# A change to a kernel

A Trainium2 kernel in raw Bass. Each change is traced through the code before it is run; then its result is given, and at the end why.

## The inputs

From the reference program:

~~~python
D_MODEL = 1024
BATCH = 1
SEQ = 1024
DEPTH = 1
N_META = 16
GRID_W = 64
HEAD_DIM = 64
N_Q_HEADS = 8
N_KV_HEADS = 2
GQA_GROUP = N_Q_HEADS // N_KV_HEADS
ATTN_WIDTH = N_Q_HEADS * HEAD_DIM
KV_WIDTH = N_KV_HEADS * HEAD_DIM
FOURIER_GROUPS = 8
FOURIER_GROUP_DIM = 64
FOURIER_WIDTH = FOURIER_GROUPS * FOURIER_GROUP_DIM
MIX_WIDTH = FOURIER_WIDTH + ATTN_WIDTH
IN_WIDTH = 2 * FOURIER_WIDTH + ATTN_WIDTH + 2 * KV_WIDTH + ATTN_WIDTH
SPLIT_POINTS = (FOURIER_WIDTH, 2 * FOURIER_WIDTH, 2 * FOURIER_WIDTH + ATTN_WIDTH,
                2 * FOURIER_WIDTH + ATTN_WIDTH + KV_WIDTH,
                2 * FOURIER_WIDTH + ATTN_WIDTH + 2 * KV_WIDTH)
Q_BLOCK = 128
ROPE_THETA = 10000.0
AXIS_ROT_DIM = HEAD_DIM // 2
AXIS_N_FREQ = AXIS_ROT_DIM // 2
EPS = 1e-6
PLE_DIM = 256
D_MIX = D_MODEL
RET_HEADS = 4
RET_HEAD_DIM = 128
RET_WIDTH = RET_HEADS * RET_HEAD_DIM
RET_CHUNK = 128
MLA_HEADS = 8
MLA_NOPE_DIM = 64
MLA_ROPE_DIM = 32
MLA_V_DIM = 64
MLA_Q_LORA = 384
def setup_inputs(seed=0):
    out = dict(first_inputs(seed))
    for name, value in second_inputs(seed + 1).items():
        if name != "x":
            out[name + "_2"] = value
    return out
def setup_inputs(seed=0):
    import zlib
    import numpy as np
    out = dict(_drawn_inputs(seed))
    spreads = {}
    factors = {'b_fmix': 3.725,
     'q_norm_g': 8.0,
     'k_norm_g': 8.0,
     'mla_q_norm_2': 7.703,
     'mla_kv_norm_2': 5.123,
     'ple_norm_2': 3.581,
     'b_ple_gate_2': 8.0,
     'ret_gn_w_2': 8.0}
    for name, (base, spread) in spreads.items():
        noise = np.random.default_rng([zlib.crc32(name.encode()), seed]).standard_normal(out[name].shape)
        drawn = base * np.exp(spread * noise) if base else spread * noise
        out[name] = __import__('jax').numpy.asarray(drawn.astype(out[name].dtype))
    for name, factor in factors.items():
        out[name] = (out[name] * factor).astype(out[name].dtype)
    return out
~~~

## The kernel

This version passes the check below. Parts that the changes do not touch are left out, as marked.

~~~python
from contextlib import ExitStack
import numpy as np
import concourse.bass as bass
from concourse import mybir
F32 = mybir.dt.float32
F32R = mybir.dt.float32r
BF16 = mybir.dt.bfloat16
I32 = mybir.dt.int32
ALU = mybir.AluOpType
ACT = mybir.ActivationFunctionType
AX = mybir.AxisListType
P = 128
# ... lines 13 to 16 left out
KT = D // P
# ... lines 18 to 26 left out
RH = 4
MH_ = 8
MQK = 96
HALF = 512
NSLAB = 18 + 8 + 4 * RH + 6 + MH_ + 8 + 6 * (DFF // 256) + 2 + 8
LOADS = []
def _stage(first, count, times=1):
    at = len(LOADS)
# ... lines 35 to 37 left out
S_OUT1 = _stage(18, 8, 2)
S_RET = _stage(26, 4 * RH)
S_LORA = _stage(42, 6)
S_MLA = _stage(48, MH_)
S_OUT2 = _stage(56, 8, 2)
S_FFN = _stage(64, 4, 2)
_stage(68, 6 * (DFF // 256) - 4)
S_PLEP = _stage(130, 2)
S_PLEG = _stage(132, 8)
NLOAD = len(LOADS)
# ... lines 48 to 58 left out
        self.sem, self.step, self.value, self.at, self.counted = sem, step, 0, {}, False
    def up(self, *names):
        self.value += self.step
        for n in names:
            assert not self.counted or self.at[n] == self.value, n
            self.at[n] = self.value
        return self.sem, self.step
    def on(self, name):
        return self.sem, self.at[name] if self.counted else self.at.get(name, self.step)
# ... lines 68 to 70 left out
    def then_inc(self, sem, by):
        return self
    def wait_ge(self, sem, value):
        return self
# ... lines 75 to 78 left out
def two_block_kernel(nc, xT, pT, pos, slabs, cols, squares, rope1, dft, wf, cd, outT):
    with ExitStack() as ctx:
        base = 16512
        top = 207 * 1024
        def at(name, shape, dt, kb):
            size = int(np.prod(shape[1:])) * (2 if dt == BF16 else 4)
            assert int(kb * 1024) + size <= top, (name, kb, size)
            return nc.alloc_sbuf_tensor_at(name, shape, dt, offset=base + int(kb * 1024))
# ... lines 87 to 91 left out
        RAW = at("wraw", [P, 2, 1024], F32, 0)
        WH = [at(f"wh{j}", [P, 1024], F32R, 8 + 4 * j) for j in range(2)]
        WL = [at(f"wl{j}", [P, 1024], F32R, 16 + 4 * j) for j in range(2)]
        COLS = at("cols", [P, NCOL], F32, 24)
        SQC = at("sqc", [P, 4, P], F32, 24.5)
# ... lines 97 to 138 left out
        MH = at("mh", [P, KT, T], F32R, 27)
        ML = at("ml", [P, KT, T], F32R, 59)
        H = at("h", [P, KT, T], F32, 92)
# ... lines 142 to 149 left out
        N1 = [at(f"n1{j}", [P, T], F32, 199 + 4 * j) for j in range(2)]
# ... lines 151 to 175 left out
        LTH = at("lth", [P, 8, HALF], F32R, 108)
        LTL = at("ltl", [P, 8, HALF], F32R, 172)
# ... lines 178 to 181 left out
        MOT = at("mot", [P, HALF], F32, 200)
# ... lines 183 to 189 stand in the diff
        HBH = [at(f"hbh{j}", [P, 2, T], F32R, 124 + 16 * j) for j in range(2)]
# ... lines 191 to 202 left out
        PS = [ctx.enter_context(nc.psum_tensor(f"ps{n}", [P, 2, HALF], F32)) for n in "abcd"]
        A, B, C, Dp = range(4)
        MUL, ADD, SUB, MAX = ALU.mult, ALU.add, ALU.subtract, ALU.max
        psum = signal("psum_written")
        acted = signal("act_written")
        vec = signal("dve_written")
        pooled = signal("pool_written")
        raw = [signal(f"slab_landed{j}", 16) for j in range(2)]
# ... lines 211 to 217 left out
        def col(name, j=0, lo=0, hi=P):
            return COLS[lo:hi, COL[name] + j:COL[name] + j + 1]
        def halves(p):
            return [(PS[p][:, 0, :], 0, HALF), (PS[p][:, 1, :], HALF, HALF)]
# ... lines 222 to 228 left out
        def pieces(p, m):
# ... lines 230 to 241 stand in the diff
                        e.wait_ge(*hi(kt))
                    if pas == 1 and lo is not None:
                        e.wait_ge(*lo(kt))
                    for o, c0, cn in outs:
                        t = e.matmul(o, lhsT=lw, rhs=xx(kt, c0, cn), start=n == 0, stop=n == total - 1,
                                     skip_group_check=True)
                    n += 1
            t.then_inc(*(psum.up(name, ("used", s)) if used else psum.up(name)))
        def split(e, s):
            j = s % 2
            e.wait_ge(*raw[j].on(s))
            if s >= 2:
                e.wait_ge(*psum.on(("used", s - 2)))
            e.tensor_tensor(WH[j][:, :], RAW[:, j, :], ONE[:, 0:1].to_broadcast([P, 1024]), MUL
# ... lines 256 to 261 stand in the diff
                rows = P if c < 8 else META
                t = e.matmul(PS[pair][0:rows, bank, c * w:c * w + w], lhsT=tile[:, c * P:c * P + rows], rhs=rhs,
                             start=first and c == 0, stop=last, skip_group_check=True)
            t.then_inc(*psum.up(name))
        def token_root(e, pair, n, w, name, meta=False, off=0):
            o = 18 * off
            t = e.activation(TOK[:, o:o + 8 * w], PS[pair][:, 0, 0:8 * w], ACT.Sqrt, scale=1.0 / n, bias=col("eps"))
            if meta:
                m = slice(o + 8 * w, o + 9 * w)
                t = e.activation(TOK[0:META, m], PS[pair][0:META, 0, 8 * w:9 * w], ACT.Sqrt, scale=1.0 / n,
# ... lines 272 to 287 left out
        def spread(e, pair, rb, name, meta=None):
# ... lines 289 to 293 left out
        def place_all(e, pair, src, name, meta=None):
# ... lines 295 to 301 left out
        def half(x, h):
            return x[:, h * HALF:h * HALF + HALF]
        def mine4(x, h):
            return x[:, 4 * h:4 * h + 4]
        def half_sums(e, pair, tile, h, name, first=True, last=True):
# ... lines 307 to 322 left out
        def low_on_pool(m):
            return m in (2, 5)
        def xh(kt, c, n):
            return XH[:, kt, c:c + n]
        def xl(kt, c, n):
# ... lines 328 to 400 left out
        def pe_f_in(e):
            for j in range(4):
# ... lines 403 to 406 left out
                project(e, S_IN1 + j, full, xh, xl, thirds(*((A, C), (B, Dp))[j % 2]), ("f_in", j),
                        hi=lambda kt: acted.on(("x high", kt)), lo=x_low)
# ... lines 409 to 425 left out
        def act_head_norm(e, j):
            pair = norm_pair[j]
# ... lines 428 to 433 left out
        def pe_head_norm(e, j):
            pair = norm_pair[j]
# ... lines 436 to 445 left out
        def dve_turn(e, j):
# ... lines 447 to 454 left out
            for q4 in range(4):
                lo, src = 32 * q4, 32 * (q4 ^ 1)
# ... lines 457 to 462 left out
        def dve_head_norm(e, j):
            pair, out = norm_pair[j], K1 if j == 0 else Q1[:, j - 1, :]
# ... lines 465 to 878 left out
        def dve_angles(e, inv, pi, ang, kround, red, name):
# ... lines 880 to 883 left out
            e.tensor_scalar(kround, kround, MAGIC, None, SUB).then_inc(*vec.up((name, 2)))
# ... lines 885 to 900 left out
        def pe_out1(e):
            for n in range(16):
# ... lines 903 to 905 left out
                project(e, S_OUT1 + n, full, mh, ml, [(quarter(n), h * HALF, HALF)], ("out1", n),
                        hi=lambda kt: acted.on(("mix1", "high", kt, h)), lo=lambda kt: vec.on(("mix1", "low", kt, h)))
                if n == 8:
                    pe_h_sums(e, 0)
                if n == 9:
                    pe_h_spread(e, 0)
            for h in range(2):
                for j, (pair, name) in enumerate(((A, "rk"), (B, "rv"))):
# ... lines 914 to 923 stand in the diff
            half_sums(e, C, ACC1, h, ("h sums1", h))
            half_sums(e, Dp, ACC2, h, ("h sums2", h))
# ... lines 926 to 929 left out
        def act_out1(e):
            e.wait_ge(*vec.on(("gated", NG - 1)))
            for m in range(KT):
                load(e, f"h{m}", H[:, m, :], xT[m][:, 0:T])
            load(e, "pos", PI[:, :], pos.broadcast_to((P, T)))
            act_split_half(e, GT, 0, "mix1")
# ... lines 936 to 941 stand in the diff
                dst = half(ACC1, h) if m == 0 else half(RS1, n % 2)
                e.activation(dst, half(H[:, m, :], h), ACT.Square).then_inc(*acted.up(("h1 sq", n)))
# ... lines 944 to 949 left out
                        act_n2(e, m, 0)
# ... lines 951 to 959 stand in the diff
        def act_h_roots(e, h):
# ... lines 961 to 965 left out
        def act_n2(e, m, h):
            e.wait_ge(*vec.on(("n2", m, h)))
# ... lines 968 to 974 stand in the diff
            for n in range(16):
                h, m = divmod(n, 8)
# ... lines 977 to 982 stand in the diff
                if n == 3:
# ... lines 984 to 999 left out
                e.wait_ge(*acted.on(("h1 sq", n)))
                if m == 0:
                    e.tensor_scalar(half(ACC2, h), half(ACC1, h), GSQ[:, 0:1], None, MUL).then_inc(*vec.up(("acc1", n)))
                else:
                    e.wait_ge(*vec.on(("acc1", n - 1)))
# ... lines 1005 to 1017 stand in the diff
            r1, r12 = mine4(R1, h), mine4(R12, h)
# ... lines 1019 to 1028 left out
        def dve_n2(e, m, h):
            if m >= 2:
                e.wait_ge(*n2_low(m - 2, h))
            e.scalar_tensor_tensor(out=half(N1[m % 2], h), in0=half(H[:, m, :], h), scalar=GG[:, m:m + 1],
                                   in1=PS[Dp][:, h, :], op0=MUL, op1=MUL).then_inc(*vec.up(("n2", m, h)))
        def dve_n2_low(e, m, h):
            e.wait_ge(*acted.on(("n2 high", m, h)))
            e.tensor_tensor(half(ML[:, m, :], h), half(N1[m % 2], h), half(MH[:, m, :], h), SUB
                            ).then_inc(*vec.up(("n2 low", m, h)))
        def dve_hn(e, m, h):
# ... lines 1039 to 1050 stand in the diff
            return x[:, n * CH:n * CH + CH]
        def place(pair, n):
            return PS[pair][:, n // 4, (n % 4) * CH:(n % 4) * CH + CH]
        def chunks(x):
            return x.rearrange("p (n c) -> p n c", c=CH)
        def pe_retention(e, h):
            s = S_RET + 4 * h
            if h >= 1:
                e.wait_ge(*vec.on(("ret out", h - 1)))
                project(e, s, full, mh, ml, halves(A), ("rk", h))
                e.wait_ge(*vec.on(("rg", h - 1)))
                project(e, s + 1, full, mh, ml, halves(B), ("rv", h))
# ... lines 1063 to 1073 left out
            if h == 0:
                e.wait_ge(*vec.on(("n2", KT - 1, 1)))
# ... lines 1076 to 1102 left out
        def act_retention(e, h):
            e.wait_ge(*psum.on(("rk", h)))
            if h == 0:
                e.wait_ge(*vec.on(("n2 low", KT - 1, 1)))
# ... lines 1107 to 1117 stand in the diff
            if h == 0:
                e.wait_ge(*landed[f"spill{KT - 1}"].on("all"))
# ... lines 1120 to 1125 stand in the diff
            e.tensor_tensor(dst[0:64, :], RRAW[64:128, :], SIN2[64:128, :], MUL)
            e.tensor_tensor(dst[64:128, :], RRAW[0:64, :], SIN2[0:64, :], MUL).then_inc(*vec.up((name + " crossed", h)))
            e.wait_ge(*vec.on((name + " crossed", h)))
            e.tensor_tensor(dst[:, :], dst[:, :], RT1[:, :], ADD).then_inc(*vec.up((name, h)))
        def dve_retention(e, h):
            if h >= 1:
                e.wait_ge(*psum.on(("ret out", h - 1)))
            else:
# ... lines 1134 to 1146 stand in the diff
            e.tensor_tensor(chunks(RRAW[:, :]), chunks(RQ[:, :]), RX[:, h, :].unsqueeze(1).to_broadcast([P, NCH, CH]), MUL)
# ... lines 1148 to 1153 left out
            for n in range(NCH - 1):
                e.wait_ge(*vec.on(("state", h, n)))
                e.scalar_tensor_tensor(out=chunk(RV, n + 1), in0=chunk(RV, n), scalar=col("gch", h), in1=place(C, n),
                                       op0=MUL, op1=ADD
# ... lines 1158 to 1161 left out
        def pe_latents(e):
            for n in range(6):
# ... lines 1164 to 1182 left out
                if 1 <= n < 5:
                    e.wait_ge(*acted.on(("gn sq", n - 1)))
# ... lines 1185 to 1189 left out
                if n == 4:
                    e.wait_ge(*vec.on("q sq sum"))
                    e.wait_ge(*vec.on(("gn mean", 3)))
                    token_sums(e, C, LSQ[0], SQC[:, 1, 0:1], 1, "q sums")
            e.wait_ge(*vec.on("kv sq sum"))
            e.wait_ge(*vec.on(("gn scaled", 3)))
            token_sums(e, Dp, LSQ[3], SQC[:, 1, 0:1], 1, "kv sums")
# ... lines 1197 to 1200 left out
        def act_latents(e):
            e.wait_ge(*vec.on(("ret out", RH - 1)))
# ... lines 1203 to 1208 stand in the diff
                    e.activation(LSQ[n][:, :], both(p), ACT.Square).then_inc(*acted.up(("lora", n)))
                else:
                    e.activation(KRR[:, :], both(p), ACT.Copy).then_inc(*acted.up(("lora", n)))
                if n < 4:
                    e.wait_ge(*vec.on(("gn mean", n)))
                    if n >= 2:
                        e.wait_ge(*psum.on(("gn sums", n - 2)))
                    e.activation(GS[n % 2][:, :], MX[:, n, :], ACT.Square).then_inc(*acted.up(("gn sq", n)))
                if 1 <= n < 5:
                    e.wait_ge(*psum.on(("gn sums", n - 1)))
# ... lines 1219 to 1223 left out
                if n == 4:
                    e.wait_ge(*psum.on("q sums"))
                    token_root(e, C, 3 * P, 1, "q root", off=1)
            e.wait_ge(*psum.on("kv sums"))
# ... lines 1228 to 1233 left out
            for j in range(2):
                e.activation(QKS[j][2][64:96, :], KRR[64:96, :], ACT.Copy).then_inc(*acted.up(("kr high", j)))
            e.wait_ge(*vec.on("kr low"))
            load(e, "mask", CMF[:, :, :], squares[4:5].rearrange("n p c -> p n c"))
        def dve_head_mean(e, n):
            e.wait_ge(*psum.on(("gn mean", n)))
            e.tensor_tensor(MX[:, n, :], MX[:, n, :], both(C), SUB).then_inc(*vec.up(("gn mean", n)))
# ... lines 1241 to 1246 left out
                                   ).then_inc(*vec.up(("gn out", n)))
# ... lines 1248 to 1253 stand in the diff
                    dve_head_mean(e, n)
# ... lines 1255 to 1263 left out
                if n == 4:
                    e.wait_ge(*acted.on(("lora", 2)))
                    e.tensor_tensor(LSQ[0][:, :], LSQ[0][:, :], LSQ[1][:, :], ADD).then_inc(*vec.up("q sq two"))
                    e.wait_ge(*vec.on("q sq two"))
                    e.tensor_tensor(LSQ[0][:, :], LSQ[0][:, :], LSQ[2][:, :], ADD).then_inc(*vec.up("q sq sum"))
# ... lines 1269 to 1271 left out
            e.tensor_tensor(LSQ[3][:, :], LSQ[3][:, :], LSQ[4][:, :], ADD).then_inc(*vec.up("kv sq sum"))
            e.wait_ge(*acted.on("kv root"))
            token_reciprocal(e, 1, "kv rstd", off=2)
            e.wait_ge(*psum.on(("gn sums", 3)))
            for lo, cnt, name, pair, spr in ((0, 3, "mla_q", C, "q spread"), (3, 2, "mla_kv", Dp, "kv spread")):
                e.wait_ge(*psum.on(spr))
                for m in range(cnt + 1):
                    if m < cnt:
                        if lo + m >= 2:
                            e.wait_ge(*vec.on(("lat low", lo + m - 2)))
                        if lo:
                            e.wait_ge(*vec.on(("lat low", lo - 1)))
# ... lines 1284 to 1466 left out
        def act_mla_out(e, U):
# ... lines 1468 to 1472 left out
            e.activation(MOT[mine, :], PS[Dp][rest, 1, :], ACT.Copy).then_inc(*acted.up(("mout", U)))
# ... lines 1474 to 1479 left out
        def pe_mla(e):
# ... lines 1481 to 1484 left out
            for U in range(NM2 + LAG):
# ... lines 1486 to 1490 left out
                if w < 4 and h + 1 < MH_:
# ... lines 1492 to 1494 left out
                if w == 5 and h + 1 < MH_:
                    pe_mla_values(e, h + 1)
        def act_mla(e):
            for n in range(4):
                act_mla_projected(e, 0, n)
# ... lines 1500 to 1505 stand in the diff
                    act_mla_parts(e, b)
                if U < NM2:
                    act_mla_exps(e, U)
                if w < 4 and h + 1 < MH_:
# ... lines 1510 to 1512 left out
                if w == 4 and h + 1 < MH_:
                    act_key_parts(e, h + 1)
# ... lines 1515 to 1526 stand in the diff
                    dve_mla_maxima(e, U)
# ... lines 1528 to 1533 left out
                if w == 3 and h + 1 < MH_:
                    dve_query_products(e, h + 1)
                if w == 4 and h + 1 < MH_:
                    dve_query_turned(e, h + 1)
                    dve_key_parts(e, h + 1)
# ... lines 1539 to 1550 stand in the diff
            for n in range(16):
# ... lines 1552 to 1556 left out
                project(e, S_OUT2 + n, full, mh, ml, [(quarter(n), h * HALF, HALF)], ("out2", n),
                        hi=lambda kt: acted.on(("mix2", "high", kt, h)), lo=lambda kt: vec.on(("mix2", "low", kt, h)))
                if n == 8:
                    pe_o2_sums(e, 0)
                if n == 9:
                    pe_o2_spread(e, 0)
                if n == 12:
                    pe_h2_sums(e, 0)
                if n == 13:
                    pe_h2_spread(e, 0)
        def pe_o2_sums(e, h):
            e.wait_ge(*vec.on(("acc3", 8 * h + 7)))
            half_sums(e, C, ACC3, h, ("o2 sums", h))
# ... lines 1570 to 1572 left out
        def pe_h2_sums(e, h):
# ... lines 1574 to 1580 stand in the diff
            e.wait_ge(*vec.on(("h2 rstd", h)))
            half_spread(e, Dp, R3, h, ("h2 spread", h))
        def act_out2(e):
            e.wait_ge(*vec.on(("mout", NM2 - 1)))
            for m in range(KT):
                load(e, f"h2{m}", H[:, m, :], hs[m])
            act_split_half(e, MX, 0, "mix2")
# ... lines 1588 to 1593 stand in the diff
                e.activation(half(RS2, n % 2) if m else half(ACC3, h), quarter(n), ACT.Square
                             ).then_inc(*acted.up(("o2 sq", n)))
# ... lines 1596 to 1602 left out
                    act_n3(e, m, 0)
# ... lines 1604 to 1620 stand in the diff
                         ).then_inc(*acted.up(("h2 root", h)))
        def act_n3(e, m, h):
            e.wait_ge(*vec.on(("n3", m, h)))
            e.activation(half(MH[:, m, :], h), half(N2[m % 2], h), ACT.Copy).then_inc(*acted.up(("n3 high", m, h)))
        def dve_out2(e):
            dve_split_half(e, MX, 0, "mix2")
            dve_split_half(e, MX, 1, "mix2")
            for n in range(16):
                h, m = divmod(n, 8)
                e.wait_ge(*acted.on(("o2 sq", n)))
                e.tensor_scalar(half(O2[:, m, :], h), quarter(n), 1.0, None, MUL).then_inc(*vec.up(("o2", n)))
                if m:
# ... lines 1633 to 1638 stand in the diff
                    dve_h2(e, m, 0)
# ... lines 1640 to 1644 left out
                    dve_n3(e, m, 0)
# ... lines 1646 to 1655 stand in the diff
        def dve_h2(e, m, h):
            e.wait_ge(*psum.on(("o2 spread", h)))
            o, x = half(O2[:, m, :], h), half(H[:, m, :], h)
            e.scalar_tensor_tensor(out=o, in0=o, scalar=col("post_mix", m), in1=PS[C][:, h, :], op0=MUL, op1=MUL
                                   ).then_inc(*vec.up(("o2 normed", m, h)))
            e.wait_ge(*landed[f"h2{m}"].on("all"))
            e.wait_ge(*vec.on(("o2 normed", m, h)))
            e.tensor_tensor(x, x, o, ADD).then_inc(*vec.up(("h2", m, h)))
            if m % 2 == 0 and m:
                dve_pair(e, m - 2, h)
        def dve_h2_rstd(e, h):
            e.wait_ge(*acted.on(("h2 root", h)))
            half_reciprocal(e, R3, h, ("h2 rstd", h))
        def dve_n3(e, m, h):
            if m < KT:
                e.wait_ge(*psum.on(("h2 spread", h)))
                if m >= 2:
                    e.wait_ge(*vec.on(("n3 low", m - 2, h)))
                e.scalar_tensor_tensor(out=half(N2[m % 2], h), in0=half(H[:, m, :], h), scalar=col("pre_ffn", m),
                                       in1=PS[Dp][:, h, :], op0=MUL, op1=MUL).then_inc(*vec.up(("n3", m, h)))
            if m >= 1:
                e.wait_ge(*acted.on(("n3 high", m - 1, h)))
                e.tensor_tensor(half(ML[:, m - 1, :], h), half(N2[(m - 1) % 2], h), half(MH[:, m - 1, :], h), SUB
# ... lines 1679 to 1685 stand in the diff
        def s_down(c):
            return S_FFN + (6 * c + 12 if c < NCK - 1 else 6 * c + 8)
        def pe_up(e, c):
            for m in range(2):
# ... lines 1690 to 1692 left out
                project(e, s_up(c) + 2 * m, full, mh, ml, halves(pg), ("gate2", c, m))
                if c >= 2:
# ... lines 1695 to 1700 stand in the diff
                        e.wait_ge(*vec.on(("o2", 12 + 2 * j + h)))
                    else:
# ... lines 1703 to 1716 stand in the diff
                e.wait_ge(*psum.on(("gate2", c, m)))
                if c == 0:
                    e.wait_ge(*vec.on(("n3 low", KT - 1, 1)))
# ... lines 1720 to 1725 left out
                e.activation(HBH[c % 2][:, m, :], HF[m][:, :], ACT.Copy).then_inc(*acted.up(("hidden high", c, m)))
# ... lines 1727 to 1795 left out
        def pe_end(e):
            for m in range(8):
# ... lines 1798 to 1802 left out
                project(e, S_PLEP + m // 4, [(2 * (m % 4), 0), (2 * (m % 4) + 1, 1)],
                        lambda kt, c, n: PH[:, kt, c:c + n], lambda kt, c, n: PL[:, kt, c:c + n], halves(p), ("ple", m),
                        hi=lambda kt: acted.on(("p high", kt)), lo=lambda kt: vec.on(("p low2", kt)), used=m % 4 == 3)
# ... lines 1806 to 1809 left out
            for n in range(16):
# ... lines 1811 to 1817 left out
                project(e, S_PLEG + m, full, lambda kt, c, n: GH[:, kt, c:c + n], lambda kt, c, n: GL[:, kt, c:c + n],
                        [(PS[m % 3][:, h, :], h * HALF, HALF)], ("ple gate", m, h),
                        hi=lambda kt: acted.on(("h3 high", kt, h)), lo=lambda kt: vec.on(("h3 low", kt, h)), used=h == 1)
                if n == 0:
                    e.wait_ge(*pooled.on(("e sum", KT - 1)))
# ... lines 1823 to 1826 left out
        def act_end(e):
            e.wait_ge(*psum.on(("up2", NCK - 1, 1)))
            load(e, "p", PR[:, :, :], pT.rearrange("a p t -> p a t"))
            for n in range(16):
# ... lines 1831 to 1836 left out
                e.activation(half(TH[0], n % 2) if m else half(HF[0], h), half(FA[:, m, :], h), ACT.Square
                             ).then_inc(*acted.up(("f sq", n)))
                if n in (3, 4):
                    e.wait_ge(*landed["p"].on("all"))
                    e.wait_ge(*psum.on(("down", NCK - 2, 7)))
# ... lines 1842 to 1848 stand in the diff
                e.activation(EB[:, m, :], both(m % 2), ACT.Copy).then_inc(*acted.up(("eb", m)))
# ... lines 1850 to 1857 stand in the diff
                    e.wait_ge(*pooled.on(("e sum", m - 2)))
                e.wait_ge(*acted.on(("eb", m)))
                e.activation((E2[m % 2] if m else HF[1])[:, :], EB[:, m, :], ACT.Square).then_inc(*acted.up(("e sq", m)))
            e.wait_ge(*psum.on("e sums"))
# ... lines 1862 to 1867 stand in the diff
                if m >= 4:
# ... lines 1869 to 1874 left out
        def act_store(e, n):
            m, h = 4 * (n // 8) + 2 * (n // 4 % 2) + n % 2, n // 2 % 2
            e.wait_ge(*vec.on(("out", "all", m, h)))
            e.dma_start(half(outT[m], h), half(H[:, m, :], h)).then_inc(*stored.up(n))
        def act_f_root(e, h):
            e.wait_ge(*psum.on(("f sums", h)))
            half_root(e, C, R2, h, ("f root", h))
        def act_h3(e, m, h):
            e.wait_ge(*vec.on(("h3", m, h)))
            e.activation(half(GH[:, m, :], h), half(H[:, m, :], h), ACT.Copy).then_inc(*acted.up(("h3 high", m, h)))
        def dve_h3(e, m, h):
            if m < KT:
# ... lines 1887 to 1891 left out
                e.tensor_tensor(x, x, f, ADD).then_inc(*vec.up(("h3", m, h)))
# ... lines 1893 to 1896 left out
        def dve_end(e):
            e.tensor_scalar(TINY[:, 40:48], COLS[:, COL["b_ple"]:COL["b_ple"] + 8], 0.5, None, MUL).then_inc(*vec.up("b half"))
            for n in range(16):
# ... lines 1900 to 1902 left out
                e.tensor_tensor(f, f, quarter(n), ADD).then_inc(*vec.up(("fa last", n)))
# ... lines 1904 to 1907 left out
                if n in (3, 4):
                    e.wait_ge(*acted.on(("p high", n - 3)))
                    e.tensor_tensor(PL[:, n - 3, :], PR[:, n - 3, :], PH[:, n - 3, :], SUB
# ... lines 1911 to 1922 stand in the diff
            for n in range(16):
                m, h = 4 * (n // 8) + 2 * (n // 4 % 2) + n % 2, n // 2 % 2
                if n % 4 == 0:
                    for x in range(m, m + 2):
# ... lines 1927 to 1932 stand in the diff
                                       ).then_inc(*vec.up(("out", "gated", m, h)))
                e.wait_ge(*vec.on(("out", "gated", m, h)))
                e.scalar_tensor_tensor(out=x, in0=o, scalar=0.5, in1=x, op0=MUL, op1=ADD
                                       ).then_inc(*vec.up(("out", "all", m, h)))
        def dve_f_sum(e, n):
            h = n // 8
            e.wait_ge(*acted.on(("f sq", n)))
            if n % 8 >= 2:
                e.wait_ge(*vec.on(("f sum", n - 1)))
            e.tensor_tensor(half(HF[0], h), half(HF[0], h), half(TH[0], n % 2), ADD).then_inc(*vec.up(("f sum", n)))
# ... lines 1943 to 1945 left out
        def pool_end(e):
            for m in range(1, 8):
                e.wait_ge(*acted.on(("e sq", m)))
                if m >= 2:
                    e.wait_ge(*pooled.on(("e sum", m - 1)))
                e.tensor_tensor(HF[1][:, :], HF[1][:, :], E2[m % 2][:, :], ADD).then_inc(*pooled.up(("e sum", m)))
        def sync_program(e):
            load(e, "cols", COLS[:, :], cols)
            for kt in range(KT):
# ... lines 1955 to 1961 stand in the diff
            pool_norm1(e)
# ... lines 1963 to 1979 stand in the diff
            pe_heads(e)
# ... lines 1981 to 2057 left out
def shape_constants():
    sq = np.zeros((13, P, P), np.float64)
    sq[0] = np.eye(P)
    sq[1] = 1.0
    sq[2, :64, :64] = sq[2, 64:, 64:] = 1.0
    sq[3] = 1.0 / P
    j = np.arange(P)
    sq[4] = np.where(j[None, :] > j[:, None], -1e30, 0.0)
# ... lines 2066 to 2090 left out
    half = np.repeat([1.0, -1.0], 64)
    sgn_mla = np.ones(P)
    sgn_mla[96:112] = -1.0
    vec = {"zeta": zeta, "gch": gch, "inv_ret": inv_ret[:, None], "inv_mla": inv_mla[:, None],
           "sgn_ret": half[:, None], "sgn_mla": sgn_mla[:, None], "eps": np.full((P, 1), EPS),
           "halfpi": np.full((P, 1), np.pi / 2)}
# ... lines 2097 to 2142 left out
def kernel(**inputs):
# ... lines 2144 to 2146 left out
    sq, rope1, dft, cd, vec = shape_constants()
# ... lines 2148 to 2173 left out
~~~

## The check

Each version is built for the chip and then run in the instruction-level simulator with its race detector on. The run must end, and the outputs must be finite and agree with the reference within bounds. A version can fail by a data race, a semaphore race, a deadlock, NaN or inf, wrong values, a read of memory that it has not written, or a refusal by the build. The simulator fills memory that was never written with NaN and refuses most reads of bytes that still belong to an earlier tile.

## Change 1, to the kernel above

~~~diff
--- before.py
+++ after.py
@@ -183,7 +183,7 @@
         CMB = at("cmb", [P, 2, P], BF16, 202)
         CMF = at("cmf", [P, 1, P], F32, 203)
         O2 = at("o2", [P, KT, T], F32, 172)
-        SQ4 = at("sq4", [P, 4, HALF], F32, 140)
+        SQ8 = at("sq8", [P, 8, HALF], F32, 140)
         N2 = [at(f"n2{j}", [P, T], F32, 124 + 4 * j) for j in range(2)]
         ACC3 = at("acc3", [P, T], F32, 132)
         RS2 = at("rs2", [P, T], F32, 136)
@@ -230,12 +230,18 @@
             (a, _, _), (b, _, _), (c, _, _) = thirds(p, m)
             return [(0, 352, a), (352, 352, b), (704, T - 704, c[:, 0:T - 704]), (T, META, c[:, T - 704:L - 704])]
         full = [(kt, kt) for kt in range(KT)]
-        def project(e, s, blocks, xh, xl, outs, name, hi=None, lo=None, m=P, used=True):
+        def on_vector(s):
+            return S_OUT1 + 2 <= s < S_FFN + 8 or s >= S_PLEP
+        def split_done(s):
+            return (vec if on_vector(s) else pooled).on(("split", s))
+        def project(e, s, blocks, xh, xl, outs, name, hi=None, lo=None, m=P, used=True, between=None):
             j = s % 2
-            e.wait_ge(*pooled.on(("split", s)))
+            e.wait_ge(*split_done(s))
             total = 3 * len(blocks)
             n = 0
             for blk, kt in blocks:
+                if between and kt in between:
+                    between[kt]()
                 wh, wl = WH[j][:, blk * P:blk * P + m], WL[j][:, blk * P:blk * P + m]
                 for pas, (lw, xx) in enumerate(((wh, xh), (wh, xl), (wl, xh))):
                     if pas == 0 and hi is not None:
@@ -256,6 +262,15 @@
                             ).then_inc(*pooled.up(("high", s)))
             e.wait_ge(*pooled.on(("high", s)))
             e.tensor_tensor(WL[j][:, :], RAW[:, j, :], WH[j][:, :], SUB).then_inc(*pooled.up(("split", s)))
+        def act_split(e, s):
+            j = s % 2
+            e.wait_ge(*raw[j].on(s))
+            e.wait_ge(*psum.on(("used", s - 2)))
+            e.activation(WH[j][:, :], RAW[:, j, :], ACT.Copy).then_inc(*acted.up(("high", s)))
+        def dve_split(e, s):
+            j = s % 2
+            e.wait_ge(*acted.on(("high", s)))
+            e.tensor_tensor(WL[j][:, :], RAW[:, j, :], WH[j][:, :], SUB).then_inc(*vec.up(("split", s)))
         def token_sums(e, pair, tile, rhs, w, name, meta=False, bank=0, first=True, last=True):
             n = 9 if meta else 8
             for c in range(n):
@@ -914,10 +929,9 @@
                     e.wait_ge(*vec.on(("h1", 12 + 2 * j + h)))
                     project(e, S_RET + j, full, mh, ml, [(PS[pair][:, h, :], h * HALF, HALF)],
                             (name, 0) if h else (name, "first half"), hi=lambda kt: acted.on(("n2 high", kt, h)),
-                            lo=lambda kt: n2_low(kt, h), used=h == 1)
+                            lo=lambda kt: n2_low(kt, h), used=h == 1,
+                            between={4: lambda: pe_h_sums(e, 1)} if h == 0 and j == 0 else None)
                     if h == 0 and j == 0:
-                        pe_h_sums(e, 1)
-                    if h == 0 and j == 1:
                         pe_h_spread(e, 1)
         def pe_h_sums(e, h):
             e.wait_ge(*vec.on(("acc1", 8 * h + 7)))
@@ -936,6 +950,7 @@
             act_split_half(e, GT, 1, "mix1")
             for n in range(16):
                 h, m = divmod(n, 8)
+                act_split(e, S_OUT1 + n + 2)
                 e.wait_ge(*vec.on(("h1", n)))
                 if m >= 3:
                     e.wait_ge(*vec.on(("acc1", n - 2)))
@@ -951,9 +966,10 @@
             act_h_roots(e, 1)
             for m in range(KT):
                 act_n2(e, m, 1)
-            for m in range(KT):
-                e.wait_ge(*n2_low(m, 1))
+            act_split(e, S_RET + 2)
+            e.wait_ge(*n2_low(KT - 1, 1))
             load(e, "rx", RX[:, :, :], squares[5:13].rearrange("n p c -> p n c"))
+        def act_spill(e):
             for m in range(KT):
                 e.wait_ge(*vec.on(("hn", m, 1)))
                 load(e, f"spill{m}", hs[m], H[:, m, :])
@@ -968,7 +984,7 @@
             e.activation(half(MH[:, m, :], h), half(N1[m % 2], h), ACT.Copy).then_inc(*acted.up(("n2 high", m, h)))
         R1, R12 = TOK[:, 0:8], TOK[:, 8:16]
         def n2_low(m, h):
-            return (pooled if h == 1 and low_on_pool(m) else vec).on(("n2 low", m, h))
+            return vec.on(("n2 low", m, h))
         def dve_out1(e):
             dve_split_half(e, GT, 0, "mix1")
             dve_split_half(e, GT, 1, "mix1")
@@ -977,6 +993,8 @@
                 e.wait_ge(*psum.on(("out1", n)))
                 e.wait_ge(*landed[f"h{m}"].on("all"))
                 e.tensor_tensor(half(H[:, m, :], h), half(H[:, m, :], h), quarter(n), ADD).then_inc(*vec.up(("h1", n)))
+                if n < 15:
+                    dve_split(e, S_OUT1 + n + 2)
                 if n == 2:
                     e.wait_ge(*landed["pos"].on("all"))
                     dve_angles(e, "inv_ret", PI[:, :], ANG[:, :], KR_[:, :], RED[:, :], "ret")
@@ -1005,13 +1023,15 @@
                     e.tensor_tensor(half(ACC1, h), half(ACC1, h), half(RS1, n % 2), ADD)
                     e.scalar_tensor_tensor(out=half(ACC2, h), in0=half(RS1, n % 2), scalar=GSQ[:, m:m + 1],
                                            in1=half(ACC2, h), op0=MUL, op1=ADD).then_inc(*vec.up(("acc1", n)))
+            dve_split(e, S_RET + 1)
             dve_h_roots(e, 1)
             e.wait_ge(*psum.on(("r1 spread", 1)))
             for m in range(KT + 1):
                 if m < KT:
                     dve_n2(e, m, 1)
-                if m >= 1 and not low_on_pool(m - 1):
+                if m >= 1:
                     dve_n2_low(e, m - 1, 1)
+            dve_split(e, S_RET + 2)
             for m in range(KT):
                 dve_hn(e, m, 1)
         def dve_h_roots(e, h):
@@ -1039,12 +1059,6 @@
             x = half(H[:, m, :], h)
             e.scalar_tensor_tensor(out=x, in0=x, scalar=col("final_g", m), in1=PS[C][:, h, :], op0=MUL, op1=MUL
                                    ).then_inc(*vec.up(("hn", m, h)))
-        def pool_out1(e):
-            for m in range(KT):
-                if low_on_pool(m):
-                    e.wait_ge(*acted.on(("n2 high", m, 1)))
-                    e.tensor_tensor(half(ML[:, m, :], 1), half(N1[m % 2], 1), half(MH[:, m, :], 1), SUB
-                                    ).then_inc(*pooled.up(("n2 low", m, 1)))
         hs = nc.dram_tensor("residual", (KT, P, T), F32, kind="Internal").ap()
         ret_scale = CH ** -0.5
         def chunk(x, n):
@@ -1107,11 +1121,17 @@
             else:
                 e.wait_ge(*psum.on(("ret out", h - 1)))
             e.activation(RRAW[:, :], both(A), ACT.Copy, scale=ret_scale).then_inc(*acted.up(("rk in", h)))
+            if h:
+                act_split(e, S_RET + 4 * h + 2)
             e.wait_ge(*psum.on(("rv", h)))
             e.activation(RV[:, :], both(B), ACT.Copy).then_inc(*acted.up(("rv in", h)))
+            act_split(e, S_RET + 4 * h + 3)
+            if h == 0:
+                act_spill(e)
             e.wait_ge(*psum.on(("rq", h)))
             e.wait_ge(*vec.on(("rk crossed", h)))
             e.activation(RRAW[:, :], both(A), ACT.Copy).then_inc(*acted.up(("rq in", h)))
+            act_split(e, S_RET + 4 * h + 4)
             e.wait_ge(*psum.on(("rv turned", h)))
             e.activation(flat(RVN), both(Dp), ACT.Copy).then_inc(*acted.up(("rvn", h)))
             e.wait_ge(*psum.on(("rg", h)))
@@ -1120,6 +1140,7 @@
             else:
                 e.wait_ge(*vec.on(("rg", h - 1)))
             e.activation(RTH[:, :], both(B), ACT.Tanh, scale=0.5).then_inc(*acted.up(("rg", h)))
+            act_split(e, S_RET + 4 * h + 5)
         def dve_turn2(e, dst, h, name):
             e.wait_ge(*acted.on((name + " in", h)))
             e.tensor_tensor(RT1[:, :], RRAW[:, :], COS2[:, :], MUL)
@@ -1134,13 +1155,18 @@
                 e.wait_ge(*vec.on(("ret", "table")))
                 e.wait_ge(*n2_low(KT - 1, 1))
             dve_turn2(e, RK, h, "rk")
+            if h:
+                dve_split(e, S_RET + 4 * h + 2)
+            dve_split(e, S_RET + 4 * h + 3)
             e.wait_ge(*vec.on(("rk", h)))
             dve_turn2(e, RQ, h, "rq")
+            dve_split(e, S_RET + 4 * h + 4)
             e.wait_ge(*psum.on(("rk turned", h)))
             e.tensor_scalar(flat(RKN), both(C), col("zeta", h), None, MUL).then_inc(*vec.up(("rkn", h)))
             e.wait_ge(*acted.on(("rg", h)))
             e.scalar_tensor_tensor(out=GR[:, h, :], in0=RTH[:, :], scalar=1.0, in1=both(B), op0=ADD, op1=MUL
                                    ).then_inc(*vec.up(("rg", h)))
+            dve_split(e, S_RET + 4 * h + 5)
             e.wait_ge(*vec.on(("rq", h)))
             if h == 0:
                 e.wait_ge(*landed["rx"].on("all"))
@@ -1203,6 +1229,7 @@
             load(e, "pos2", PI2[:, :], pos.broadcast_to((P, T)))
             for n in range(6):
                 p = (A, B)[n % 2]
+                act_split(e, S_LORA + n + 2)
                 e.wait_ge(*psum.on(("lora", n)))
                 if n < 5:
                     e.activation(CQR[:, n, :], both(p), ACT.Copy)
@@ -1248,6 +1275,7 @@
         def dve_latents(e):
             mla = [TAB[n][:, :] for n in range(3)]
             for n in range(6):
+                dve_split(e, S_LORA + n + 2)
                 if n >= 2:
                     dve_head_scaled(e, n - 2)
                 if n < 4:
@@ -1500,6 +1528,7 @@
             act_key_parts(e, 0)
             act_query_parts(e, 0)
             act_mla_values(e, 0)
+            act_split(e, S_MLA + 2)
             for U in range(NM2 + LAG):
                 b, h, w = U - LAG, U // 8, U % 8
                 if b >= 0:
@@ -1515,12 +1544,15 @@
                 if w == 5 and h + 1 < MH_:
                     act_query_parts(e, h + 1)
                     act_mla_values(e, h + 1)
+                if w == 6 and h + 1 < MH_:
+                    act_split(e, S_MLA + h + 3)
         def dve_mla(e):
             dve_query_products(e, 0)
             dve_query_turned(e, 0)
             dve_key_parts(e, 0)
             dve_query_parts(e, 0)
             dve_mla_values(e, 0)
+            dve_split(e, S_MLA + 2)
             for U in range(NM2 + LAG):
                 b, h, w = U - LAG, U // 8, U % 8
                 if U < NM2:
@@ -1539,12 +1571,10 @@
                 if w == 5 and h + 1 < MH_:
                     dve_query_parts(e, h + 1)
                     dve_mla_values(e, h + 1)
+                if w == 6 and h + 1 < MH_:
+                    dve_split(e, S_MLA + h + 3)
         def pool_mla(e):
-            split(e, S_MLA)
-            split(e, S_MLA + 1)
             for U in range(NM2):
-                if U % 8 == 3 and U // 8 + 2 < MH_:
-                    split(e, S_MLA + U // 8 + 2)
                 pool_mla_norms(e, U)
         R2, R3 = TOK[:, 0:8], TOK[:, 8:16]
         def pe_out2(e):
@@ -1574,7 +1604,7 @@
             for m in range(0, KT, 2):
                 e.wait_ge(*vec.on(("h2 pair", m, h)))
                 for c in range(4):
-                    t = e.matmul(PS[Dp][:, h, c:c + 1], lhsT=SQ4[:, m % 4, c * P:c * P + P], rhs=SQC[:, 1, 0:1],
+                    t = e.matmul(PS[Dp][:, h, c:c + 1], lhsT=SQ8[:, m, c * P:c * P + P], rhs=SQC[:, 1, 0:1],
                                  start=m == 0 and c == 0, stop=m == KT - 2, skip_group_check=True)
                 t.then_inc(*psum.up(("h2 sums", m, h)))
         def pe_h2_spread(e, h):
@@ -1588,6 +1618,7 @@
             act_split_half(e, MX, 1, "mix2")
             for n in range(16):
                 h, m = divmod(n, 8)
+                act_split(e, S_OUT2 + n + 2)
                 e.wait_ge(*psum.on(("out2", n)))
                 if m >= 3:
                     e.wait_ge(*vec.on(("acc3", n - 2)))
@@ -1604,17 +1635,24 @@
             act_o2_root(e, 1)
             for m in range(KT):
                 act_h2_square(e, m, 1)
+                if m in (1, 5):
+                    act_split(e, S_FFN + 2 + m // 4)
+            act_split(e, S_FFN + 4)
             act_h2_root(e, 1)
             for m in range(KT):
                 act_n3(e, m, 1)
+                if m == 3:
+                    act_split(e, S_FFN + 5)
+            act_split(e, S_FFN + 6)
+            act_split(e, S_FFN + 7)
         def act_o2_root(e, h):
             e.wait_ge(*psum.on(("o2 sums", h)))
             half_root(e, C, R2, h, ("o2 root", h))
         def act_h2_square(e, m, h):
             e.wait_ge(*vec.on(("h2", m, h)))
-            if m >= 4:
-                e.wait_ge(*psum.on(("h2 sums", (m - 4) // 2 * 2, h)))
-            e.activation(SQ4[:, m % 4, :], half(H[:, m, :], h), ACT.Square).then_inc(*acted.up(("h2 sq", m, h)))
+            if h:
+                e.wait_ge(*psum.on(("h2 sums", KT - 2, 0)))
+            e.activation(SQ8[:, m, :], half(H[:, m, :], h), ACT.Square).then_inc(*acted.up(("h2 sq", m, h)))
         def act_h2_root(e, h):
             e.wait_ge(*psum.on(("h2 sums", KT - 2, h)))
             e.activation(mine4(R3, h), PS[Dp][:, h, 0:4], ACT.Sqrt, scale=1.0 / D, bias=col("eps")
@@ -1633,6 +1671,7 @@
                     if m >= 2:
                         e.wait_ge(*vec.on(("acc3", n - 1)))
                     e.tensor_tensor(half(ACC3, h), half(ACC3, h), half(RS2, n % 2), ADD).then_inc(*vec.up(("acc3", n)))
+                dve_split(e, S_OUT2 + n + 2)
                 if n == 8:
                     dve_o2_rstd(e, 0)
                 for m in {9: range(0, 3), 10: range(3, 6), 11: range(6, 8)}.get(n, ()):
@@ -1646,10 +1685,17 @@
             dve_o2_rstd(e, 1)
             for m in range(KT):
                 dve_h2(e, m, 1)
+                if m in (1, 5):
+                    dve_split(e, S_FFN + 2 + m // 4)
             dve_pair(e, KT - 2, 1)
+            dve_split(e, S_FFN + 4)
             dve_h2_rstd(e, 1)
             for m in range(KT + 1):
                 dve_n3(e, m, 1)
+                if m == 4:
+                    dve_split(e, S_FFN + 5)
+            dve_split(e, S_FFN + 6)
+            dve_split(e, S_FFN + 7)
         def dve_o2_rstd(e, h):
             e.wait_ge(*acted.on(("o2 root", h)))
             half_reciprocal(e, R2, h, ("o2 rstd", h))
@@ -1679,7 +1725,7 @@
                                 ).then_inc(*vec.up(("n3 low", m - 1, h)))
         def dve_pair(e, m, h):
             e.wait_ge(*acted.on(("h2 sq", m + 1, h)))
-            e.tensor_tensor(SQ4[:, m % 4, :], SQ4[:, m % 4, :], SQ4[:, m % 4 + 1, :], ADD).then_inc(*vec.up(("h2 pair", m, h)))
+            e.tensor_tensor(SQ8[:, m, :], SQ8[:, m, :], SQ8[:, m + 1, :], ADD).then_inc(*vec.up(("h2 pair", m, h)))
         NCK = DFF // 256
         def s_up(c):
             return S_FFN + 6 * c + 2
@@ -1695,6 +1741,8 @@
                     e.wait_ge(*vec.on(("fa", c - 2, 4 + pu)))
                 project(e, s_up(c) + 2 * m + 1, full, mh, ml, halves(pu), ("up2", c, m))
         def pe_up_first(e):
+            chains = [{4: lambda: pe_o2_sums(e, 1)}, None, None,
+                      {4: lambda: pe_h2_sums(e, 1), 7: lambda: pe_h2_spread(e, 1)}]
             for h in range(2):
                 for j, (pair, name) in enumerate(((A, "gate2"), (B, "up2"), (C, "gate2"), (Dp, "up2"))):
                     if j < 2:
@@ -1703,14 +1751,10 @@
                         e.wait_ge(*vec.on(("o2 normed" if j == 2 else "n3", KT - 1, h)))
                     project(e, S_FFN + 4 * h + j, full, mh, ml, [(PS[pair][:, h, :], h * HALF, HALF)],
                             (name, 0, j // 2) if h else (name, "first half", j // 2),
-                            hi=lambda kt: acted.on(("n3 high", kt, h)), lo=lambda kt: vec.on(("n3 low", kt, h)))
+                            hi=lambda kt: acted.on(("n3 high", kt, h)), lo=lambda kt: vec.on(("n3 low", kt, h)),
+                            between=chains[j] if h == 0 else None)
                     if h == 0 and j == 0:
-                        pe_o2_sums(e, 1)
-                    if h == 0 and j == 1:
                         pe_o2_spread(e, 1)
-                    if h == 0 and j == 3:
-                        pe_h2_sums(e, 1)
-                        pe_h2_spread(e, 1)
         def act_up(e, c):
             for m in range(2):
                 pg = (A, C)[m]
@@ -1842,7 +1886,11 @@
                     e.activation(PH[:, n - 3, :], PR[:, n - 3, :], ACT.Copy).then_inc(*acted.up(("p high", n - 3)))
                 if n == 9:
                     act_f_root(e, 0)
+                if n in (12, 15):
+                    act_split(e, S_PLEP + n // 15)
             for m in range(8):
+                if m == 4:
+                    act_split(e, S_PLEG)
                 e.wait_ge(*psum.on(("ple", m)))
                 if m == 6:
                     e.wait_ge(*vec.on(("p low2", 1)))
@@ -1850,8 +1898,10 @@
                 if m == 1:
                     act_f_root(e, 1)
                 act_h3(e, m, 0)
+            act_split(e, S_PLEG + 1)
             for m in range(KT):
                 act_h3(e, m, 1)
+            for m in range(KT):
                 if m == 0:
                     e.wait_ge(*vec.on(("hidden low", NCK - 1, 1)))
                 if m >= 3:
@@ -1862,6 +1912,8 @@
             e.activation(R3, PS[Dp][:, 0, 0:8], ACT.Sqrt, scale=1.0 / D, bias=col("eps")).then_inc(*acted.up("e root"))
             for n in range(16):
                 m, h = 4 * (n // 8) + 2 * (n // 4 % 2) + n % 2, n // 2 % 2
+                if h == 1 and m + 2 < KT:
+                    act_split(e, S_PLEG + m + 2)
                 e.wait_ge(*psum.on(("ple gate", m, h)))
                 if n == 0:
                     e.wait_ge(*vec.on("b half"))
@@ -1911,12 +1963,17 @@
                                     ).then_inc(*vec.up(("p low2", n - 3)))
                 if n == 10:
                     dve_f_rstd(e, 0)
+                if n in (12, 15):
+                    dve_split(e, S_PLEP + n // 15)
             for m in range(KT + 1):
                 if m == 3:
                     dve_f_rstd(e, 1)
                 dve_h3(e, m, 0)
+            dve_split(e, S_PLEG)
             for m in range(KT + 1):
                 dve_h3(e, m, 1)
+                if m == 3:
+                    dve_split(e, S_PLEG + 1)
             e.wait_ge(*acted.on("e root"))
             e.reciprocal(R3, R3).then_inc(*vec.up("e rstd"))
             e.wait_ge(*psum.on("e spread"))
@@ -1927,6 +1984,8 @@
                         e.scalar_tensor_tensor(out=EB[:, x, :], in0=EB[:, x, :], scalar=col("ple_norm", x), in1=both(Dp),
                                                op0=MUL, op1=MUL).then_inc(*vec.up(("e", x)))
                 o, x = half(OB[m % 4], h), half(H[:, m, :], h)
+                if h == 1 and m + 2 < KT:
+                    dve_split(e, S_PLEG + m + 2)
                 e.wait_ge(*acted.on(("ple gate", m, h)))
                 e.wait_ge(*vec.on(("e", m)))
                 e.scalar_tensor_tensor(out=o, in0=o, scalar=1.0, in1=half(EB[:, m, :], h), op0=ADD, op1=MUL
@@ -1955,7 +2014,7 @@
                 load(e, f"x{kt}", X[:, kt, :], xT[kt])
             for s, slab in enumerate(LOADS):
                 if s >= 2:
-                    e.wait_ge(*pooled.on(("split", s - 2)))
+                    e.wait_ge(*split_done(s - 2))
                 e.dma_start(RAW[:, s % 2, :], slabs[slab]).then_inc(*raw[s % 2].up(s))
             e.wait_ge(*stored.on(15))
         def pool_program(e):
@@ -1963,17 +2022,10 @@
             for s in range(2, S_OUT1 + 2):
                 split(e, s)
             pool_attention(e)
-            for s in range(S_OUT1 + 2, S_RET + 2):
-                split(e, s)
-            pool_out1(e)
-            for s in range(S_RET + 2, S_MLA):
-                split(e, s)
             pool_mla(e)
-            for s in range(S_OUT2, S_PLEG + 2):
+            for s in range(S_FFN + 8, S_PLEP):
                 split(e, s)
             pool_end(e)
-            for s in range(S_PLEG + 2, NLOAD):
-                split(e, s)
         def tensor_program(e):
             pe_norm1(e)
             pe_f_in(e)
~~~

### Trace

1. Hunks in order.
- SQ4 becomes SQ8, 16 KiB at 140.
- `project` gains `between` and `split_done`.
- `act_split` and `dve_split` are new: RAW, WH, WL, signals acted and vec.
- `pe_out1`: h sums move into the first S_RET product.
- `act_out1`/`dve_out1`: splits S_OUT1+2 to S_RET+2. `act_spill` is separated, n2 low goes wholly to vec, `pool_out1` is removed.
- Retention, latents and MLA gain splits; `pool_mla` loses its own.
- out2: SQ8 indices, splits to S_FFN+7.
- `pe_up_first`: chains inside products.
- `act_end`/`dve_end`: PLEP and PLEG splits; the e-square loop is detached.
- `sync_program` waits `split_done(s - 2)`; `pool_program` keeps 2..19 and 88..149.

2. Slab numbers. `_stage` with times gives S_OUT1=18, S_RET=34, S_LORA=50, S_MLA=56, S_OUT2=64, S_FFN=80. NSLAB and the printed 130 give NCK=11, so S_PLEP=150, S_PLEG=152, NLOAD=160. `on_vector` covers 20..87 and 150..159.

3. Is every slab split once, in one order on both engines?
- ACT: out1 n=0..15 gives 20..35, then 36. Retention h=0 gives 37, 38, 39; h=1 gives 40..43; h=3 gives 48..51. Latents give 52..57, MLA 58 then 59..65 (h=0..6). out2 gives 66..81, then 82..87. End gives 150, 151, 152, 153, then 154..159 at n=2,3,6,7,10,11.
- DVE: 20..34, 35 after the loop, 36, and the same list after. Pool has 2..19 and 88..149; 0 and 1 precede in unchanged code.
No number is missing or doubled.

4. Do the split buffers race? `act_split` waits raw(s) and `psum.on(("used", s - 2))`, then writes WH[j]. `dve_split` waits `acted.on(("high", s))` before it reads RAW and WH and writes WL[j], so both waits reach it through ACT. PE waits vec split(s), which follows both writes. SyncE refills RAW after split(s-2), which follows both reads. DVE's read of WH in split s-2 precedes PE's used(s-2), hence ACT's next write. At 20 the old owner is Pool's 18, closed by used(18); at 88 `split` waits used(86), and at 150 used(148) serves.

5. Legality of the ACT write: SBUF fp32 to a F32R SBUF tile by Copy, the form `act_n2` already uses into MH. WL takes the difference from whatever WH holds, so the rounding cancels. The Trainium skill states that copy-like functions appear in every table set.

6. out1, could ACT and DVE wait on each other? ACT trip n waits used(18+n), product n; that needs split 18+n, made by DVE at trip n-2. DVE adds h1(n), then waits high(20+n), which does not need h1(n). At n=0 slabs 18 and 19 are Pool's. At n=9, split 29 waits only product 9, whose split 27 came at DVE trip 7. At n=15 ACT makes 35 from used(33); DVE splits 35 before `dve_h_roots(e, 1)`. No cycle.

7. Inside the S_RET product at kt=4, `pe_h_sums(e, 1)` waits acc1 15. That comes before DVE's split 35, and the product itself needs split 34 from trip 14. The open group is in A bank 0; the sums go to C and Dp bank 1. Per the skill's PSUM page a first matmul clears bits only in its own bank, so the open group survives.

8. Removed Pool lows: consumers are PE `lo`, `dve_n2`, the rx load and retention's guards, all through `n2_low`, now vec. One wait on low(7,1) replaces eight: `dve_n2_low` runs for m=0..7 in order on one counter. Each waited n2 high, so N1's ACT reads are also done.

9. `act_spill` moves behind RRAW and RV copies. Does something lose the hn wait? hn uses H, COLS and C bank 1. PE's turn of RK into C needs vec rk, which DVE issues after hn. RRAW and RV never waited for spill landings, so in the passing order they could not safely lie in H; RTH still waits `landed[f"spill{KT - 1}"]`, now issued earlier on the same ACT stream. DVE finishes hn(7,1) before retention and needs only high(36) first, from used(34), which rests on lows already issued. That holds.

10. Retention, h=0: ACT makes 37 after rv; DVE reaches 37 after rk crossed, which needs only rk in. 38 follows rq in, 39 follows rg. For h=2, rk uses 42 and rv 43, both finished in h=1; 44 follows rk, and PE's rq then proceeds. Each ACT split waits a product whose result ACT already consumed. No circular wait.

11. Latents: trip n waits used(50+n), product n, before `dve_head_scaled(e, n - 2)`. Does PE need that scaling before product n? Lines 1164 to 1182 are left out. Printed PE waits (gn sq n-1, q sq sum and gn mean 3 at n=4, kv sq sum and gn scaled 3 after the loop) are compatible: q sq sum comes at DVE trip 4 after split 56, which needs only product 4. Nothing visible closes a cycle.

12. MLA: 58 follows head 0's values. At w=6 slab 59+h waits used(57+h), head h+1, whose values ACT took at w=5; at h=6 that is 63. DVE's split is last in its trip, after `dve_mla_maxima(e, U)`, so ACT's exps are not held. The new slab is first needed one head later.

13. SQ8: bytes 140 to 156 KiB, where SQ4 ended at 148. Printed neighbours are RS2 (to 140) and O2 (from 172). HBH[1] starts at 140, as before, and is written after the sums via n3 and the gate products. Other tiles there are left out. Half 0 writes slots 0..7 once each; `dve_pair` folds m+1 into m, PE reads even m. Half 1 waits `("h2 sums", KT - 2, 0)`, after all PE reads and pairs. Slots are written before being read.

14. FFN chain. PE 80: at kt=4 o2 sums(1), then o2 spread(1) after. DVE h2(0..1,1), split 82 from used(80). h2 to m=5, split 83 from used(81). PE 81 then 82 precede 83, whose kt=4 waits h2 pairs up to 6. Those need squares 6 and 7, which ACT reaches after 83. ACT's 84 waits used(82), already done before 83 begins. At kt=7 h2 spread waits h2 rstd, after DVE's 84. Then n3; ACT's 85 after m=3 waits used(83), which finishes straight after the spread; DVE reaches 85 after n3(4). 86 waits used(84), which needs all lows, issued before. Sums sit in Dp bank 1 while Dp bank 0 accumulates: separate banks.

15. End. 150 at n=12 and 151 at n=15 wait used(148) and used(149); the last down loop's slab order is left out, but at n=15 all its products can finish. 152 at ple m=4 waits used(150), set at m=3. 153 follows ple 7; DVE reaches it after h3(3,1), with all h3(.,0) done. Gate n=2 makes 154 from used(152), needed first at n=4. The e squares now follow h3; Pool's sums wait only on them and on Pool's own earlier sums, and PE needs them after gate n=0, which does not depend on them.

16. Weighing. No fault follows from the printed lines. The riskiest access is ACT's write of WH, closed by `e.wait_ge(*psum.on(("used", s - 2)))`; the riskiest order is the FFN chain, closed by used(82) preceding product 83. Hidden residue: PE's latents order and the tiles at 148 to 156 KiB. The forecast is a pass.

Verdict before the run: it passes the check (chance of passing: 83 in 100).

### Result

The version passed the check. It also gave the right result on a Trainium2 chip.

## Why change 1 passed

A near version deadlocked:

~~~text
DeadlockException: Deadlock detected!
simulate(): machine quiescent with 8 timeline(s) still parked — deadlock:
  Core 0: DVE waits for ACT, ACT waits for PE, PE waits for DVE.
  Core 0: DVE is stuck at I-18324 (TensorTensor, kernel.py:273): act_written (Sem101) is 821 and must be >= 824. ACT I-2540 (Activation, kernel.py:1655) would add 1, but ACT is stuck at it; 140 more instructions would add to it.
  Core 0: ACT is stuck at I-2540 (Activation, kernel.py:1655): psum_written (Sem100) is 613 and must be >= 614. PE I-11241 (Matmult, kernel.py:1607) would add 1, but comes 16 instructions after I-11217, where PE is stuck; 175 more instructions would add to it.
[cut]
~~~

From that version to this one:

~~~diff
--- before.py
+++ after.py
@@ -184,5 +184,5 @@
         CMF = at("cmf", [P, 1, P], F32, 203)
         O2 = at("o2", [P, KT, T], F32, 172)
-        SQ4 = at("sq4", [P, 4, HALF], F32, 140)
+        SQ8 = at("sq8", [P, 8, HALF], F32, 140)
         N2 = [at(f"n2{j}", [P, T], F32, 124 + 4 * j) for j in range(2)]
         ACC3 = at("acc3", [P, T], F32, 132)
@@ -1605,5 +1605,5 @@
                 e.wait_ge(*vec.on(("h2 pair", m, h)))
                 for c in range(4):
-                    t = e.matmul(PS[Dp][:, h, c:c + 1], lhsT=SQ4[:, m % 4, c * P:c * P + P], rhs=SQC[:, 1, 0:1],
+                    t = e.matmul(PS[Dp][:, h, c:c + 1], lhsT=SQ8[:, m, c * P:c * P + P], rhs=SQC[:, 1, 0:1],
                                  start=m == 0 and c == 0, stop=m == KT - 2, skip_group_check=True)
                 t.then_inc(*psum.up(("h2 sums", m, h)))
@@ -1651,7 +1651,7 @@
         def act_h2_square(e, m, h):
             e.wait_ge(*vec.on(("h2", m, h)))
-            if m >= 4:
-                e.wait_ge(*psum.on(("h2 sums", (m - 4) // 2 * 2, h)))
-            e.activation(SQ4[:, m % 4, :], half(H[:, m, :], h), ACT.Square).then_inc(*acted.up(("h2 sq", m, h)))
+            if h:
+                e.wait_ge(*psum.on(("h2 sums", KT - 2, 0)))
+            e.activation(SQ8[:, m, :], half(H[:, m, :], h), ACT.Square).then_inc(*acted.up(("h2 sq", m, h)))
         def act_h2_root(e, h):
             e.wait_ge(*psum.on(("h2 sums", KT - 2, h)))
@@ -1726,5 +1726,5 @@
         def dve_pair(e, m, h):
             e.wait_ge(*acted.on(("h2 sq", m + 1, h)))
-            e.tensor_tensor(SQ4[:, m % 4, :], SQ4[:, m % 4, :], SQ4[:, m % 4 + 1, :], ADD).then_inc(*vec.up(("h2 pair", m, h)))
+            e.tensor_tensor(SQ8[:, m, :], SQ8[:, m, :], SQ8[:, m + 1, :], ADD).then_inc(*vec.up(("h2 pair", m, h)))
         NCK = DFF // 256
         def s_up(c):
~~~

The riskiest place is product `S_FFN + 3` (slab 83), whose `between` entry at kt=4 runs `pe_h2_sums(e, 1)`. Its slab is split at m=5 of the half-1 squares, so nothing before that split may wait for those sums.

The near version broke this. With four slots, square (4,1) waited for `("h2 sums", 0, 1)`, which sits inside product 83. ACT is parked at the `act_h2_square` activation, needing 614 of `psum_written` from the sums matmul. DVE is parked in `dve_split`, needing `act_written` 824 from 821: squares 4 and 5 and high(83) are exactly three increments. PE waits for DVE: the count that follows puts it at the start of product 83, where split 83 is the wait that the parked DVE has not met. Its missing matmul comes 16 instructions on: 3 passes over kt 0..3 make 12, plus 4 sums matmuls. The ids and instruction names are in the message; slab 83 follows from these counts.

SQ8 gives every m its own slot, so the only sums that a half-1 square waits for are `("h2 sums", KT - 2, 0)`, finished on PE before product 83. `dve_pair` and the matmul index the same slots. The rule comes from the code: a split that a product needs must not sit behind a wait on work placed inside that product. The near version on a chip: not run.

The trace in hindsight. Steps 13 and 14 together decide it: half-1 squares wait for no sums but those of half 0, so split 83 precedes product 83. Step 16 credits the order to "used(82) preceding product 83"; that closes slab 84, while the wait that kept 83 free is the half-0 one of step 13, and the four-slot cycle was never considered.

Step 12 is false in "first needed one head later": by its own numbering, slab 59+h is (for h up to 4) head h+3, projected while `U // 8` is h+2, two heads later. It is harmless.

Step 8 is false in "all through `n2_low`": ACT's guard in `act_retention` is written `vec.on(("n2 low", KT - 1, 1))`. It names the same signal, so this too is harmless.

Steps 9 (RRAW and RV not in H, PE's turn of RK waiting for vec rk), 11 and 13 (tiles at 148 to 156 KiB) rest on left-out lines or inference. The pass settles the latents order and those bytes for the simulator; the chip's result was right too.

To carry over. When reductions are moved inside a matmul product and that product's weights are split by the engines that feed the reductions, check that no slot-reuse wait before the split depends on those same reductions.
